# A change to a kernel

A Trainium2 kernel in raw Bass. Each change is traced through the code before it is run; then its result is given, and at the end why.

## The inputs

From the reference program:

~~~python
D_MODEL = 1024
BATCH = 1
SEQ = 512
DEPTH = 1
D_MIX = D_MODEL
D_ATTN = D_MIX // 2
D_LRU = D_MIX - D_ATTN
HEAD_DIM = 64
N_ATTN_HEADS = D_ATTN // HEAD_DIM
N_LRU_BLOCKS = 8
LRU_BLOCK = D_LRU // N_LRU_BLOCKS
CONV_WIDTH = 4
LRU_C = 8.0
Q_BLOCK = 128
N_GROUPS = 4
EXPERTS_PER_GROUP = 4
N_EXPERTS = N_GROUPS * EXPERTS_PER_GROUP
TOP_K_IN_GROUP = 2
D_EXPERT = D_MODEL // 2
LN_EPS = 1e-5
RMS_EPS = 1e-6
NEG_INF = -1e30
DEEPNORM_ALPHA = (2.0 * DEPTH) ** 0.25
DEEPNORM_BETA = (8.0 * DEPTH) ** -0.25
D_IN = 3 * D_ATTN + N_ATTN_HEADS + 2 * D_LRU
_first_inputs = first_inputs
_narrow_inputs = first_inputs
GRID_W = 64
CTX_LEN = 256
NA_HEADS = 8
NA_WIN_R = 8
NA_WIN_C = 16
GQA_HEADS = 8
GQA_KV_HEADS = 2
ROPE_THETA = 10000.0
N_EXPERTS_2 = 32
TOP_K = 4
D_FF = D_MODEL
SWIGLU_LIMIT = 7.0
SWIGLU_ALPHA = 1.702
EXPERT_BLOCK = 128
NORM_EPS = 1e-6
NA_WIDTH = NA_HEADS * HEAD_DIM
GQA_WIDTH = GQA_HEADS * HEAD_DIM
GQA_KV_WIDTH = GQA_KV_HEADS * HEAD_DIM
def setup_inputs(seed=0):
    out = dict(first_inputs(seed))
    for name, value in second_inputs(seed + 1).items():
        if name != "x":
            out[name + "_2"] = value
    return out
def setup_inputs(seed=0):
    import zlib
    import numpy as np
    out = dict(_drawn_inputs(seed))
    spreads = {}
    factors = {'ctx_2': 6.953,
     'c_ctx_2': 2.818,
     'b_mod_2': 8.0,
     'g_pre_mix_2': 8.0,
     'g_post_mix_2': 8.0,
     'g_pre_ffn_2': 8.0,
     'g_post_ffn_2': 28.038,
     'rpb_2': 51.382,
     'g_qnorm_2': 8.0,
     'g_knorm_2': 8.0,
     'b_router_2': 47.466,
     'b_gu_2': 43.319,
     'b_dn_2': 64.0}
    for name, (base, spread) in spreads.items():
        noise = np.random.default_rng([zlib.crc32(name.encode()), seed]).standard_normal(out[name].shape)
        drawn = base * np.exp(spread * noise) if base else spread * noise
        out[name] = __import__('jax').numpy.asarray(drawn.astype(out[name].dtype))
    for name, factor in factors.items():
        out[name] = (out[name] * factor).astype(out[name].dtype)
    return out
~~~

## The kernel

This version passes the check below. Parts that the changes do not touch are left out, as marked.

~~~python
from collections import namedtuple
from contextlib import ExitStack, contextmanager
import concourse.bass as bass
from concourse import mybir
F32 = mybir.dt.float32
F32R = mybir.dt.float32r
I32 = mybir.dt.int32
U32 = mybir.dt.uint32
ALU = mybir.AluOpType
ACT = mybir.ActivationFunctionType
AX = mybir.AxisListType
P = 128
D = 1024
KD = D // P
T = 512
TT = T // P
CTX = 256
TC = CTX // P
HD = 64
NH = 8
DA = 512
ALPHA = 2.0 ** 0.25
# ... lines 23 to 28 stand in the diff
def split3(eng, out, a, b, start, stop):
    eng.matmul(out, a[0], b[0], start=start, stop=False)
    eng.matmul(out, a[0], b[1], start=False, stop=False)
    return eng.matmul(out, a[1], b[0], start=False, stop=stop)
# ... lines 33 to 41 left out
    before = nc.snapshot_sems()
# ... lines 43 to 48 left out
def sems(nc, ctx, prefix, *names):
    return namedtuple("Semaphores", names)(*[nc.alloc_semaphore(name=f"{prefix}_{n}") for n in names])
def stream_sems(nc, ctx, prefix, k, used=None, after=None, offset=0, more_hi=()):
    s = Parts()
# ... lines 53 to 59 stand in the diff
    s.landed = [nc.alloc_semaphore(name=(f"{prefix}_landed{i}")) for i in range(SLOTS)]
    return s
def used_by(s, c, per=0, j=0):
    return s.after[c] if s.after is not None else per * j + (c + 1 + s.offset)
def load_chunk(sp, k, s, src, c, per=0, j=0):
    if per or c >= SLOTS:
        sp.wait_ge(s.chunk_used, used_by(s, c - SLOTS, per, j))
    dst = s.raw[c % SLOTS]
# ... lines 68 to 74 stand in the diff
    if whole:
        act.wait_ge(s.hi_made, per * j + c)
        act.sem_inc(s.hi_made, 1)
        return
    if per or c >= len(s.hi):
        act.wait_ge(s.chunk_used, used_by(s, c - len(s.hi), per, j))
    act.activation(s.hi[c % len(s.hi)], s.raw[c % SLOTS], ACT.Copy).then_inc(s.hi_made, 1)
def make_lo(dve, k, s, c, per=0, j=0, whole=False):
# ... lines 83 to 87 left out
    dve.tensor_tensor(s.lo[c % SLOTS], s.raw[c % SLOTS], s.hi[c % len(s.hi)].bitcast(F32),
                      ALU.subtract).then_inc(s.lo_made, 1)
def chunk_halves(pe, k, s, c, width, per=0, j=0):
    pe.wait_ge(s.lo_made, per * j + c + 1)
    hi = s.hi[c % len(s.hi)].rearrange("p (a b) -> p a b", b=width)
    lo = s.lo[c % SLOTS].rearrange("p (a b) -> p a b", b=width)
    return hi, lo
NBIAS = 6 * KD
COLUMNS = {}
def column_rows(a):
    rows = [("conv_w", a["conv_w"].rearrange("o w (j p) -> (o w j) p", p=P)),
            ("conv_b", a["conv_b"].rearrange("o (j p) -> (o j) p", p=P)),
            ("b_rg", a["b_rg"].rearrange("o (j p) -> (o j) p", p=P)),
            ("b_ig", a["b_ig"].rearrange("o (j p) -> (o j) p", p=P)),
            ("lam", a["lru_lambda"].rearrange("o (j p) -> (o j) p", p=P)),
            ("g_lru", a["g_lru"].rearrange("o (j p) -> (o j) p", p=P)),
# ... lines 104 to 110 left out
    for name, ap in rows:
        COLUMNS[name] = (at, ap.shape[0])
        at += ap.shape[0]
# ... lines 114 to 118 left out
    rows, nrows = column_rows(a)
# ... lines 120 to 124 left out
        block = ctx.enter_context(nc.Block())
        @block.sync
        def _(sp):
            for name, ap in rows:
                at, n = COLUMNS[name]
                sp.dma_start(row_tile[at:at + n, :], ap).then_inc(s.loaded, 16)
            for i, b in enumerate(("b_ada", "b_mod_2")):
                sp.dma_start(bias_tile[i * NBIAS:(i + 1) * NBIAS, :],
                             a[b].rearrange("o (j p) -> (o j) p", p=P)).then_inc(s.loaded, 16)
            sp.dma_start(k.x[:], a["x"].rearrange("o (t p) d -> p (o t) d", p=P)).then_inc(s.x_loaded, 16)
            sp.wait_ge(s.x_loaded, 16)
# ... lines 136 to 159 left out
        def _(pe):
            pe.wait_ge(s.loaded, 16 * (len(rows) + 2))
            pe.wait_ge(s.made, 1)
            pe.transpose(turned, row_tile, k.ident[0:nrows, 0:nrows])
            pe.transpose(bias_turned, bias_tile, k.ident[0:2 * NBIAS, 0:2 * NBIAS]).then_inc(s.turned, 1)
        @block.scalar
        def _(act):
            act.wait_ge(s.copied, 1)
            act.activation(k.silu[:], k.cols[:, COLUMNS["c1"][0]:COLUMNS["c1"][0] + 3 * KD],
                           ACT.Sigmoid).then_inc(s.sig, 1)
        @block.vector
        def _(dve):
            dve.wait_ge(s.turned, 1)
            dve.tensor_copy(k.bias_cols[:], bias_turned)
            dve.tensor_copy(k.cols[:], turned).then_inc(s.copied, 1)
            dve.wait_ge(s.copied, 1)
            dve.wait_ge(s.sig, 1)
            dve.tensor_tensor(k.silu[:], k.silu[:], k.cols[:, COLUMNS["c1"][0]:COLUMNS["c1"][0] + 3 * KD],
                              ALU.mult).then_inc(s.silu, 1)
NQ = 4
NACC = 4
class Modulation:
    def __init__(self, nc, ctx, name, jobs, acc, psum, slots, turns=1):
        self.jobs, self.acc, self.psum, self.slots = jobs, acc, psum, slots
        self.s = sems(nc, ctx, name, "used", "acc", "summed", "put", "stored", "chain")
        self.landed = [nc.alloc_semaphore(name=f"{name}_landed{i}") for i in range(len(slots))]
# ... lines 186 to 193 left out
        self.rows = sum(job[7] is not None for job in jobs)
# ... lines 195 to 197 left out
        for n, ((_, piece), w, _) in enumerate(self.pieces):
# ... lines 199 to 205 left out
    def accumulate(self, k, dve, u):
        for n, q, kk, i in self.steps[u * self.per:(u + 1) * self.per]:
# ... lines 208 to 211 left out
            scale = k.silu[:, KD * cond + 2 * q + kk:KD * cond + 2 * q + kk + 1]
# ... lines 213 to 262 left out
        block = ctx.enter_context(nc.Block())
        @block.sync
        def _(sp):
            m.load(sp)
        @block.vector
        def _(dve):
            m.accumulate(k, dve, 0)
            m.put(k, dve, range(len(jobs)))
        @block.tensor
        def _(pe):
            m.sum(k, pe, range(len(jobs)))
        @block.gpsimd
        def _(pool):
            m.store(pool)
def normalise(nc, k, name, src, ntt, width, dst, centre, eps, gain=None, bias=None, store=None, gate=None):
    halves = width // 512
    with stage(nc) as ctx:
        s = sems(nc, ctx, name, "rows", "chain", "ready", "root", "done", "stored")
# ... lines 281 to 286 left out
        block = ctx.enter_context(nc.Block())
        @block.sync
        def _(sp):
            if gain is not None:
                sp.dma_start(gain_t, gain.partition_broadcast(P)).then_inc(s.rows, 16)
            if bias is not None:
                sp.dma_start(bias_t, bias.partition_broadcast(P)).then_inc(s.rows, 16)
            if gate is not None:
                sp.dma_start(bias_t, gate.partition_broadcast(P)).then_inc(s.rows, 16)
            if store is not None:
                for t in range(ntt):
                    sp.wait_ge(s.done, t + 1)
                    sp.dma_start(store[t], dst[:, t, :]).then_inc(s.stored, 16)
                sp.wait_ge(s.stored, 16 * ntt)
        @block.vector
        def _(dve):
            link = chain(dve, s.chain)
            for t in range(ntt):
# ... lines 305 to 307 left out
            for t in range(ntt):
# ... lines 309 to 317 left out
            if gain is not None:
                dve.wait_ge(s.rows, 16 * (1 + (bias is not None) + (gate is not None)))
            out = src if gate is not None else dst
            if gate is not None:
                link(dve.tensor_tensor(gain_t, gain_t, bias_t, ALU.mult))
            if centre and gain is not None:
                for t in range(ntt):
# ... lines 325 to 328 left out
            for t in range(ntt):
# ... lines 330 to 335 left out
                elif gain is not None:
# ... lines 337 to 341 left out
                    if gate is not None:
# ... lines 343 to 345 left out
                    ins = dve.tensor_scalar(dst[:, t, :], src[:, t, :], rstd[:, t:t + 1], None, ALU.mult)
                ins.then_inc(s.done, 1)
        @block.scalar
# ... lines 349 to 360 stand in the diff
                if i >= 2:
                    pe.wait_ge(s.whole, i - 1)
                for t in range(ntt):
                    ins = pe.transpose(k.psum[:, i % 2, t * P:(t + 1) * P], src[:, t, i * P:(i + 1) * P], k.ident[:])
                ins.then_inc(s.turned, 1)
        @block.scalar
        def _(act):
            for i in range(nk):
                act.wait_ge(s.turned, i + 1)
                if plain is None and i >= 2:
                    act.wait_ge(s.lo, i - 1)
                out = plain[:, i, :] if plain is not None else whole[:, i % 2, :]
                bias = shift[:, i:i + 1] if shift is not None else 0.0
                if shift is not None:
                    ins = act.activation(out, k.psum[:, i % 2, 0:n], ACT.Identity, bias=bias, scale=scale[:, i:i + 1])
                elif scale is not None:
                    ins = act.activation(out, k.psum[:, i % 2, 0:n], ACT.Identity, scale=scale[:, i:i + 1])
                else:
                    ins = act.activation(out, k.psum[:, i % 2, 0:n], ACT.Copy)
                ins.then_inc(s.whole, 1)
                if plain is None:
                    act.wait_ge(s.whole, i + 1)
                    act.activation(hi[:, i, :], whole[:, i % 2, :], ACT.Copy).then_inc(s.hi, 1)
        @block.vector
        def _(dve):
            if plain is None:
                for i in range(nk):
# ... lines 388 to 394 stand in the diff
        for use in ch["uses"]:
            count = use["tokens"] // P if use["kind"] == "T" else ch["width"] // P
            outs += [(n, use, i) for i in range(count)]
    after = [sum(o[0] <= n for o in outs) for n in range(len(chunks))]
    stores = [m for m, (_, use, _) in enumerate(outs) if "store" in use]
    with stage(nc) as ctx:
# ... lines 401 to 406 stand in the diff
            @block.gpsimd
            def _(pool):
                mod.load(pool)
                mod.store(pool)
        @block.sync
        def _(sp):
            for n, ch in enumerate(chunks):
                if n == min(2, len(chunks) - 1):
                    for dst, src in loads:
# ... lines 416 to 422 stand in the diff
                    continue
                eng.wait_ge(s.multiplied, m + 1)
                if m in stores and stores.index(m) >= 4:
# ... lines 426 to 433 left out
        def _(act):
            link = chain(act, s.chain)
            for n in range(min(HI_SLOTS, len(chunks))):
                make_hi(act, k, ss, n)
            for n in range(len(chunks)):
                if not on_dve:
                    empty(act, link, n)
                if n + HI_SLOTS < len(chunks):
                    make_hi(act, k, ss, n + HI_SLOTS)
            for i in range(min(4, len(stores))):
                act.wait_ge(stored[i], 16 * len([x for x in range(len(stores)) if x % 4 == i]))
        @block.vector
        def _(dve):
            link = chain(dve, s.chain)
            for n in range(min(HI_SLOTS, len(chunks))):
                make_lo(dve, k, ss, n)
            if rows is not None or loads:
                dve.wait_ge(s.rows, 16 * (len(loads) + (rows is not None)))
            for n in range(len(chunks)):
                if on_dve:
                    empty(dve, link, n)
                if n + HI_SLOTS < len(chunks):
                    make_lo(dve, k, ss, n + HI_SLOTS)
                if mod is not None:
                    mod.put(k, dve, mod.ready(n - 3))
                    mod.accumulate(k, dve, n)
            if mod is not None:
                for n in range(len(chunks) - 3, len(chunks)):
                    mod.put(k, dve, mod.ready(n))
        @block.tensor
        def _(pe):
            current = None
            for m, (n, use, i) in enumerate(outs):
                ch = chunks[n]
                if n != current:
                    if mod is not None:
                        mod.sum(k, pe, mod.ready(n - 2))
                    w = chunk_halves(pe, k, ss, n, ch["width"])
# ... lines 472 to 474 left out
                nk = ch["src"].shape[1]
# ... lines 476 to 491 left out
def column_chunk(w, first, width=256):
    return w[:, first:first + width].rearrange("(k p) n -> p k n", p=P)
# ... lines 494 to 504 left out
def gates_and_lru(nc, k, a, u, z, cum, t1, t2, t3, t4, xb, gb, xc, r, ig, gl, out):
    NJ = DA // P
    HW = HD
    with stage(nc) as ctx:
# ... lines 509 to 518 left out
        block = ctx.enter_context(nc.Block())
        @block.gpsimd
        def _(pool):
            pool.memset(xb[:, :, 0:3], 0.0)
            pool.memset(w_r, 0.0)
            pool.memset(w_i, 0.0).then_inc(s.zeroed, 1)
        @block.sync
        def _(sp):
            first = 3 * DA
            sp.dma_start(w_f, a["w_in"][0, :, first:first + NH].rearrange("(k p) n -> p k n", p=P),
                         allow_slow_non_contiguous=True).then_inc(s.f_loaded, 16)
            sp.dma_start(b_f, a["b_f"].rearrange("o h -> h o")).then_inc(s.f_loaded, 16)
            sp.wait_ge(s.zeroed, 1)
            for w, t in (("w_rg", w_r), ("w_ig", w_i)):
                for half in range(2):
                    rows = slice(half * HW, (half + 1) * HW)
                    for j in range(NJ):
                        sp.dma_start(t[rows, j, rows], a[w][0, 2 * j + half]).then_inc(s.loaded, 16)
# ... lines 537 to 596 left out
        def _(pe):
            pe.wait_ge(s.split, 2)
            for kk in range(KD):
                ins = split3(pe, k.psum[0:NH, 0, :], (w_hi[:, kk, :], w_lo[:, kk, :]),
                             [x[:, kk, :] for x in u], kk == 0, kk == KD - 1)
            ins.then_inc(s.multiplied, 1)
            pe.wait_ge(s.loaded, 16 * 4 * NJ)
            pe.wait_ge(s.conv, 1)
            pe.wait_ge(s.biased, 1)
            for i, (w, j) in enumerate((w, j) for w in (w_r, w_i) for j in range(NJ)):
                pe.matmul(k.psum[:, i, :], w[:, j, :], xc[:, j, :], start=True, stop=True).then_inc(s.gates, 1)
        @block.scalar
        def _(act):
            act.wait_ge(s.multiplied, 1)
            act.wait_ge(s.f_loaded, 32)
            act.activation(z, k.psum[0:NH, 0, :], ACT.Identity, bias=b_f).then_inc(s.biased, 1)
            act.wait_ge(s.biased, 2)
            act.activation(t1, t1, ACT.Exp, scale=-1.0).then_inc(s.exp, 1)
            act.wait_ge(s.lam, 1)
            act.activation(e, e, ACT.Exp, scale=-1.0).then_inc(s.lam_exp, 1)
# ... lines 617 to 620 left out
            act.activation(flat(gl), flat(gl), ACT.Tanh, scale=0.7978845608028654).then_inc(s.tanh, 1)
# ... lines 622 to 624 left out
            for j in range(NJ):
                act.activation(xc[:, j, :], r[:, j, :], ACT.Tanh, scale=rate[:, j:j + 1]).then_inc(s.tanh_a, 1)
            act.wait_ge(s.tanh_a, NJ)
            for j in range(NJ):
                act.activation(r[:, j, :], r[:, j, :], ACT.Exp, scale=rate[:, j:j + 1]).then_inc(s.tanh_a, 1)
            act.wait_ge(s.variance, 1)
            act.activation(flat(xc), flat(gb), ACT.Sqrt).then_inc(s.root, 1)
def attention(nc, k, name, units, probs, turned, beside=None):
# ... lines 633 to 635 left out
    with stage(nc) as ctx:
# ... lines 637 to 644 left out
        block = ctx.enter_context(nc.Block())
        if m is not None:
            @block.sync
            def _(sp):
                m.load(sp)
            @block.gpsimd
            def _(pool):
                m.store(pool)
# ... lines 653 to 690 left out
        def _(dve):
            link = chain(dve, s.chain)
            def find_max(u):
                dve.wait_ge(s.scored, u + 1)
                if units[u]["bias"] is not None:
                    bias = units[u]["bias"]
                    part = logits[:, u % 2, 0:bias.shape[1]]
# ... lines 698 to 702 left out
            def scale(u):
# ... lines 704 to 711 left out
            for u in range(last + 4):
                if 1 <= u <= last + 1:
                    scale(u - 1)
# ... lines 715 to 723 left out
        def _(act):
# ... lines 725 to 734 left out
            def read_turned(u):
                if u >= 2:
                    act.wait_ge(s.mixed, u - 1)
                for i, (g0, g1) in enumerate(groups[u]):
# ... lines 739 to 741 left out
                                   k.psum[:, 4 + m % 2, 0:(g1 - g0) * P], ACT.Copy).then_inc(s.turned_read, 1)
            for u in range(last + 2):
                if u <= last:
# ... lines 745 to 755 stand in the diff
            flat = lambda t: t.rearrange("p j n -> p (j n)")
            for b, (whole, gain, _, _) in enumerate(branches):
                rstd = k.pair[:, b, :]
                dve.wait_ge(s.summed, b + 1)
                dve.tensor_scalar(rstd, k.psum[:, b, :], 1.0 / DA, 1e-6, ALU.mult, ALU.add).then_inc(s.mean, 1)
            for b, (whole, gain, _, _) in enumerate(branches):
# ... lines 762 to 767 left out
            for b, (whole, _, hi, lo) in enumerate(branches):
                dve.wait_ge(s.hi, b + 1)
                dve.tensor_tensor(flat(lo), flat(whole), flat(hi).bitcast(F32), ALU.subtract)
        @block.tensor
        def _(pe):
            for b in range(len(branches)):
                pe.wait_ge(s.squared, b + 1)
                for j in range(NJ):
                    ins = pe.matmul(k.psum[:, b, :], k.ones[:], squares[b][:, j, :], start=j == 0, stop=j == NJ - 1)
                ins.then_inc(s.summed, 1)
        @block.scalar
        def _(act):
            for b, (whole, _, _, _) in enumerate(branches):
                act.activation(squares[b].rearrange("p j n -> p (j n)"), whole.rearrange("p j n -> p (j n)"),
                               ACT.Square).then_inc(s.squared, 1)
            for b in range(len(branches)):
                act.wait_ge(s.mean, b + 1)
                act.activation(k.pair[:, b, :], k.pair[:, b, :], ACT.Sqrt).then_inc(s.root, 1)
            for b, (whole, _, hi, _) in enumerate(branches):
# ... lines 787 to 797 stand in the diff
                act.activation(flat(hi), flat(whole), ACT.Copy).then_inc(s.hi, 1)
        @block.vector
        def _(dve):
            for i, (whole, hi, lo) in enumerate(tiles):
                dve.wait_ge(s.hi, i + 1)
                dve.tensor_tensor(flat(lo), flat(whole), flat(hi).bitcast(F32), ALU.subtract)
def block_one_mixer(nc, k, a):
    w_1, w_2 = a["w_ada"], a["w_mod_2"]
    g_mix, g_ffn = col(k, "g_mix", 0, KD), col(k, "g_ffn", 0, KD)
    mod, gate = k.mod, k.gate_rows
    modulation(nc, k, "mod1", [(w_1, 0, 0, 0, "plain", mod["sh1"], None, None),
                               (w_1, 0, 1, 0, "plus one", mod["sc1"], None, None)])
    later = [[(w_1, 0, 2, 0, "plus one", mod["gt1"], None, gate[0:1, :]),
             (w_1, 0, 3, 0, "plain", mod["sh2"], None, gate[4:5, :]),
             (w_1, 0, 4, 0, "plus one", mod["sc2"], None, gate[5:6, :]),
             (w_1, 0, 5, 0, "plus one", mod["gt2"], None, gate[1:2, :])],
             [(w_2, 1, 0, 1, "plain", mod["sh1_2"], None, None),
             (w_2, 1, 0, 2, "plain", mod["shc"], None, None),
             (w_2, 1, 1, 1, "gain", mod["sc1_2"], g_mix, None),
             (w_2, 1, 1, 2, "gain", mod["scc"], g_mix, None),
             (w_2, 1, 2, 1, "plain", mod["gt1_2"], None, gate[2:3, :]),
             (w_2, 1, 3, 1, "plain", mod["sh2_2"], None, gate[6:7, :]),
             (w_2, 1, 4, 1, "gain", mod["sc2_2"], g_ffn, gate[7:8, :]),
             (w_2, 1, 5, 1, "plain", mod["gt2_2"], None, gate[3:4, :])]]
    arena = k.arena
    def beside_in(nc, ctx, turns):
        acc = [k.rows[:, 0, :], k.rows[:, 1, :], k.pair[:].rearrange("p a n -> p (a n)"), arena[:, 23060:23060 + D]]
        return Modulation(nc, ctx, "mod1b", later[0], acc, [k.psum[:, b, 0:KD] for b in (4, 5)],
                          [arena[:, CHUNK * i:CHUNK * (i + 1)] for i in range(2)], turns)
    def beside_attention(nc, ctx, turns):
        return Modulation(nc, ctx, "mod2", later[1], [arena[:, 4096 + D * i:4096 + D * (i + 1)] for i in range(NACC)],
                          [k.psum[:, b, 0:KD] for b in (1, 3)], [k.ring[:, i, :] for i in range(SLOTS)], turns)
    def area(first, n, cols, dtype=F32):
        t = (k.arena if dtype is F32 else k.arena_r)[:, first:first + n * cols]
        return t.rearrange("p (a b) -> p a b", a=n)
    xn = area(0, TT, D)
    u = (area(4096, KD, T, F32R), area(8192, KD, T, F32R))
    q, kf, v = area(12288, 4, T), area(14336, 4, T), area(16384, TT, DA)
# ... lines 836 to 842 stand in the diff
        return put
    def put_t(dst, c0):
        def put(act, link, psum, i):
# ... lines 846 to 859 stand in the diff
                  area(6144, 4, T), lru)
    probs, turned, o = area(0, 2, T), area(1024, 2, T), area(2048, 4, T)
    units = []
    for h in range(NH):
        rows, j = slice(HD * (h % 2), HD * (h % 2) + HD), h // 2
        for t in range(TT):
            n = (t + 1) * P
            units.append(dict(
# ... lines 868 to 870 left out
                bias=None, n=n, v=[v[:, g, h * HD:(h + 1) * HD] for g in range(t + 1)],
                out=o[rows, j, t * P:(t + 1) * P]))
    attention(nc, k, "at1", units, probs, turned.rearrange("p b (g n) -> p b g n", n=P), beside_attention)
# ... lines 874 to 880 stand in the diff
    def put(h):
        cols = slice(256 * h, 256 * (h + 1))
        def step(dve, link, psum, i):
            tmp = quarter(k, i)
            link(dve.tensor_tensor(tmp, psum[:, 0:256], gate[:, cols], ALU.mult))
            return dve.scalar_tensor_tensor(out=k.x[:, i, cols], in0=k.x[:, i, cols], scalar=ALPHA,
                                            in1=tmp, op0=ALU.mult, op1=ALU.add)
# ... lines 888 to 894 stand in the diff
    shape[axis] = n
    return ap.broadcast_to(shape)
def route(nc, k, name, u, routers, experts, top, groups):
    E, G = experts, groups
    W = E + G
    R = k.route
    NI = R.max_items + 1
    with stage(nc) as ctx:
# ... lines 903 to 905 left out
        def take(*shape):
            n = 1
            for x in shape:
# ... lines 909 to 911 left out
            if len(shape) == 1:
                return ap
            letters = "abcd"[:len(shape)]
            return ap.rearrange(f"p ({' '.join(letters)}) -> p {' '.join(letters)}",
                                **{x: y for x, y in zip(letters, shape)})
        w, bias, logits = take(KD, W), take(W), take(TT, W)
# ... lines 918 to 928 left out
        block = ctx.enter_context(nc.Block())
        @block.sync
        def _(sp):
            c = 0
            for ws, bs in routers:
                n = ws.shape[1]
                sp.dma_start(w[:, :, c:c + n], ws.rearrange("(k p) n -> p k n", p=P),
                             allow_slow_non_contiguous=True).then_inc(s.loaded, 16)
                sp.dma_start(bias[:, c:c + n], bs.partition_broadcast(P)).then_inc(s.loaded, 16)
                c += n
        @block.tensor
        def _(pe):
            pe.wait_ge(s.loaded, 32 * len(routers))
            for t in range(TT):
                for kk in range(KD):
# ... lines 944 to 960 left out
        def _(act):
            if G:
                act.wait_ge(s.gexp_in, 1)
                act.activation(g_shift, g_shift, ACT.Exp).then_inc(s.gexp, 1)
            act.wait_ge(s.wexp_in, 1)
            act.activation(shifted, shifted, ACT.Exp).then_inc(s.wexp, 1)
# ... lines 967 to 1058 left out
def experts(nc, k, name, m):
    R = k.route
# ... lines 1061 to 1071 left out
    def tiles(n, rounded=False):
# ... lines 1073 to 1077 left out
    gate, sig, prod = (take(512) for _ in range(3))
# ... lines 1079 to 1088 left out
    FIRST = SLOTS
    UP, YB, TB = 0, 4, 6
    with stage(nc) as ctx:
# ... lines 1092 to 1094 left out
        ss = stream_sems(nc, ctx, name, k, offset=FIRST, more_hi=more_hi)
        block = ctx.enter_context(nc.Block())
        PAIRS = (R.max_items - 1) // 2
        def chunks(j, groups, c0):
            return [(c0 + 2 * g + kh, g, kh) for g in range(len(groups)) for kh in range(2)]
        @block.sync
        def _(sp):
            if biased:
                for half in range(2):
                    for b, raw in zip(m.bias, bias_raw):
                        sp.dma_start(raw[32 * half:32 * half + b.shape[0], :], b).then_inc(s.bias, 16)
# ... lines 1106 to 1163 left out
        def _(pe):
# ... lines 1165 to 1181 left out
            def up(p, groups, c0, per, j, before=None):
                for c, g, kh in chunks(j, groups, c0):
# ... lines 1184 to 1198 left out
                    ins.then_inc(ss.chunk_used, 1)
            def down(j, c0, per, jj):
                pe.wait_ge(s.h_lo, jj)
                for q in range(nB):
# ... lines 1203 to 1217 left out
                    ins.then_inc(ss.chunk_used, 1)
# ... lines 1219 to 1247 left out
        def _(act):
# ... lines 1249 to 1260 left out
            def sigmoid(j, half, free=True):
                q = len(A) * j + half
                if m.swiglu:
# ... lines 1264 to 1266 left out
                    act.activation(sig, gate, ACT.Sigmoid, scale=1.702).then_inc(s.sig, 1)
# ... lines 1268 to 1284 left out
            for c in range(nA + nC):
# ... lines 1286 to 1288 left out
                if c == nA + 1 and not m.swiglu:
                    act.wait_ge(ss.chunk_used, FIRST + nA)
# ... lines 1291 to 1293 left out
            with act.Fori(0, PAIRS) as i:
                for p in (1, 2):
                    j = 2 * i + p
                    with act.If(j < n):
                        for l in range(PER):
# ... lines 1299 to 1304 left out
                            if l == nA + 2:
                                if m.swiglu:
                                    sigmoid(j, 0)
                                else:
                                    act.wait_ge(ss.chunk_used, PER * j + (FIRST - nB + nA))
                                    sigmoid(j, 0)
                        act.wait_ge(ss.chunk_used, PER * j + (FIRST + nA))
# ... lines 1312 to 1319 left out
            act.wait_ge(ss.chunk_used, PER * n + FIRST)
            put_y(n - 1)
        @block.vector
        def _(dve):
# ... lines 1324 to 1337 left out
            def clip(j, half, used):
                dve.wait_ge(ss.chunk_used, used + FIRST)
                q = 2 * j + half
                dve.tensor_scalar(gate, k.psum[:, UP + 2 * half, :], 7.0, None, ALU.min).then_inc(s.clipped, 1)
# ... lines 1342 to 1354 left out
            def silu_up(j, used):
                dve.wait_ge(ss.chunk_used, used + FIRST)
# ... lines 1357 to 1360 left out
            dve.sem_inc(ss.chunk_used, FIRST)
# ... lines 1362 to 1425 left out
def combine(nc, k, name, top, y, gate_dram=None):
    R = k.route
# ... lines 1428 to 1430 left out
    gate = k.rows[:, 0, :]
    with stage(nc) as ctx:
        s = sems(nc, ctx, name, "rows", "added", "chain")
        landed_y = [nc.alloc_semaphore(name=(f"{name}_y{i}")) for i in range(NB)]
        block = ctx.enter_context(nc.Block())
        @block.sync
        def _(sp):
            if gate_dram is not None:
                sp.dma_start(gate, gate_dram[0].partition_broadcast(P)).then_inc(s.rows, 16)
            for m in range(TT * top):
                t, r = m // top, m % top
                if m >= NB:
                    sp.wait_ge(s.added, m - NB + 1)
                sp.dma_start(got[:, m % NB, :], y[r * T + t * P:r * T + (t + 1) * P, :]).then_inc(landed_y[m % NB], 16)
# ... lines 1445 to 1465 left out
def moe_inputs(nc, k, name, centre, eps, scale, shift):
    xn = k.arena[:, 0:TT * D].rearrange("p (t d) -> p t d", t=TT)
# ... lines 1468 to 1497 left out
def load_tiles(nc, k, name, loads):
    with stage(nc) as ctx:
        s = sems(nc, ctx, name, "loaded")
        block = ctx.enter_context(nc.Block())
        @block.sync
        def _(sp):
            for dst, src in loads:
                sp.dma_start(dst, src).then_inc(s.loaded, 16)
            sp.wait_ge(s.loaded, 16 * len(loads))
def rotate_heads(nc, k, name, src, heads, ntt, n_rot, gain, scale, outs, scratch, tables):
    n = ntt * heads
    with stage(nc) as ctx:
# ... lines 1510 to 1512 left out
        squares = scratch[:, 64:64 + n * HD].rearrange("p (m d) -> p m d", d=HD)
        cos, sin = tables
        flat = src.rearrange("p t h d -> p (t h) d")
        block = ctx.enter_context(nc.Block())
        @block.sync
        def _(sp):
            sp.dma_start(g, gain.partition_broadcast(P)).then_inc(s.loaded, 16)
        @block.scalar
        def _(act):
            act.wait_ge(s.mean, 1)
            act.activation(rstd, mean, ACT.Sqrt).then_inc(s.root, 1)
# ... lines 1524 to 1554 left out
def neighbour_bias(nc, k, a, table, mask):
    size = NH * RPB_R * RPB_C
    zeros = k.small[0:1, 0:RPB_PAD]
    with stage(nc) as ctx:
        s = sems(nc, ctx, "nb", "zero", "padded", "chain", "masked", "reversed", "read")
        loaded = [nc.alloc_semaphore(name=f"nb_loaded{h}") for h in range(NH)]
        flip = k.pair[:, 0, 0:P]
        span = NDR * GRID_W // 2
        block = ctx.enter_context(nc.Block())
# ... lines 1564 to 1584 left out
        def _(sp):
            sp.wait_ge(s.zero, 1)
            pad = k.rpb_pad.rearrange("(o n) -> o n", o=1)
            sp.dma_start(pad[:, 0:RPB_PAD], zeros).then_inc(s.padded, 16)
            sp.dma_start(pad[:, RPB_PAD + size:], zeros).then_inc(s.padded, 16)
            sp.dma_start(pad[:, RPB_PAD:RPB_PAD + size], a["rpb_2"].rearrange("o h r c -> o (h r c)")).then_inc(s.padded, 16)
            sp.wait_ge(s.padded, 48)
            for h in range(NH):
                for half in range(2):
                    first = RPB_PAD + (h * RPB_R + 1 - half) * RPB_C + WIN_C - 1 - (GRID_W - 1)
                    src = bass.AP(k.rpb_pad.tensor, first, [[1, GRID_W], [RPB_C, NDR], [1, GRID_W]])
                    sp.dma_start(table[64 * (1 - half):64 * (1 - half) + 64, h], src).then_inc(loaded[h], 16)
        @block.tensor
        def _(pe):
            pe.wait_ge(s.masked, 1)
            flat = table.rearrange("p h j c -> p (h j c)")
            for m in range(2 * NH):
                if m % 2 == 0:
                    pe.wait_ge(loaded[m // 2], 32)
                if m >= 4:
                    pe.wait_ge(s.read, m - 3)
                pe.matmul(k.psum[:, m % 4, 0:span], flip, flat[:, m * span:(m + 1) * span],
                          start=True, stop=True).then_inc(s.reversed, 1)
        @block.vector
        def _(dve):
            flat = table.rearrange("p h j c -> p (h j) c")
            rows = NDR // 2
            for m in range(2 * NH):
                dve.wait_ge(s.reversed, m + 1)
                dve.tensor_tensor(flat[:, m * rows:(m + 1) * rows, :],
                                  k.psum[:, m % 4, 0:span].rearrange("p (j c) -> p j c", c=GRID_W),
                                  wide(mask, 1, rows), ALU.add).then_inc(s.read, 1)
def block_two_mixer(nc, k, a):
    def area(first, n, cols, dtype=F32):
        t = (k.arena if dtype is F32 else k.arena_r)[:, first:first + n * cols]
        return t.rearrange("p (a b) -> p a b", a=n)
    xn = area(0, TT, D)
    u = (area(4096, KD, T, F32R), area(8192, KD, T, F32R))
    normalise(nc, k, "n2", k.x, TT, D, xn, False, 1e-6)
    turn(nc, k, "t2", xn, TT, KD, k.mod["sc1_2"], k.mod["sh1_2"], *u)
    ctx_x, ctx_n = area(0, TC, D), area(2048, TC, D)
# ... lines 1626 to 1632 stand in the diff
    def use_f(dst, j0, first, uu, tokens, scale=1.0):
        return dict(kind="F", u=uu, tokens=tokens, put=lambda act, link, psum, i: act.activation(
            dst[:, j0 + i, first:first + tokens], psum[:, 0:tokens], ACT.Copy, scale=scale))
    def use_t(dst, t0, c0, uu, tokens):
        return dict(kind="T", u=uu, tokens=tokens, put=lambda act, link, psum, i: act.activation(
            dst[:, t0 + i, c0:c0 + 256], psum[:, 0:256], ACT.Copy))
    staged = [0]
    def use_gate(branch, c0):
# ... lines 1641 to 1643 left out
        return dict(kind="T", u=u, tokens=T, put=put,
                    store=lambda i: k.branch_gates[branch, i * P:(i + 1) * P, c0:c0 + 256])
    w = a["w_in_2"][0]
    at, chunks = 0, []
    for h in range(2):
        chunks.append((at + 256 * h, [use_f(ka, 2 * h, 0, u, T), use_f(ka, 2 * h, T, uc, CTX)]))
    at += DA
    for h in range(2):
        chunks.append((at + 256 * h, [use_t(va, 0, 256 * h, u, T), use_t(va, TT, 256 * h, uc, CTX)]))
    at += DA
    chunks.append((at, [use_t(kvb, 0, 0, u, T), use_t(kvb, TT, 0, uc, CTX)]))
    at += 2 * KV
    for h in range(2):
        chunks.append((at + 256 * h, [use_f(qa, 2 * h, 0, u, T, HD ** -0.5)]))
    at += DA
    for h in range(2):
        chunks.append((at + 256 * h, [use_t(qb, 0, 256 * h, u, T)]))
    at += DA
# ... lines 1662 to 1668 stand in the diff
    qr, kr = area(4608, TT, DA), area(6656, TT + TC, KV)
    scratch = k.arena[:, 7424:7424 + 4096]
    q_kv = qr.rearrange("p t (m g d) -> p t g m d", m=4, g=2)
    rotate_heads(nc, k, "rq", qb.rearrange("p t (h d) -> p t h d", d=HD), NH, TT, TT, a["g_qnorm_2"][0], HD ** -0.5,
                 [(4 * g, 4, lambda t, g=g: q_kv[:, t, g]) for g in range(2)], scratch, tables)
    kc = area(11520, TT + TC, KV)
    copy_tiles(nc, k, "kc", kc, kvb[:, :, 0:KV])
    rotate_heads(nc, k, "rk", kc.rearrange("p t (h d) -> p t h d", d=HD), 2, TT + TC, TT, a["g_knorm_2"][0], 1.0,
                 [(0, 2, lambda t: kr[:, t, :].rearrange("p (h d) -> p h d", d=HD))], scratch, tables)
    qbt, kbt = area(11520, 4, T), area(13568, 1, KEYS)
    turn(nc, k, "tq", qr, TT, 4, None, None, None, None, plain=qbt)
    turn(nc, k, "tk", kr[:, 0:TT], TT, 1, None, None, None, None, plain=kbt[:, :, 0:T])
    turn(nc, k, "tkc", kr[:, TT:], TC, 1, None, None, None, None, plain=kbt[:, :, T:])
    table = k.arena[:, 4096:4096 + NH * NDR * GRID_W].rearrange("p (h j c) -> p h j c", h=NH, j=NDR)
    neighbour_bias(nc, k, a, table, k.arena[:, 11264:11264 + GRID_W])
    oa, ob = area(14336, 4, T), area(4096, 4, T)
# ... lines 1685 to 1687 left out
    for h in range(NH):
        rows, j = slice(HD * (h % 2), HD * (h % 2) + HD), h // 2
        for t in range(TT):
            q = qa[rows, j, t * P:(t + 1) * P]
            first = NDR - GRID_H - 2 * t
            units.append(dict(
# ... lines 1694 to 1696 left out
                v=[va[:, g, h * HD:(h + 1) * HD] for g in range(TT + TC)], out=oa[rows, j, t * P:(t + 1) * P]))
    attention(nc, k, "na", units, probs, turned)
    units = []
    for h in range(NH):
        kv = h // 4
        rows = slice(HD * kv, HD * kv + HD)
        for t in range(TT):
            q = qbt[rows, h % 4, t * P:(t + 1) * P]
            units.append(dict(
                products=[(slice(0, T), q, kbt[rows, 0, 0:T], True, True),
                          (slice(T, KEYS), q, kbt[rows, 0, T:KEYS], True, True)],
                bias=None, n=KEYS, v=[kvb[:, g, KV + HD * kv:KV + HD * kv + HD] for g in range(TT + TC)],
                out=ob[HD * (h % 2):HD * (h % 2) + HD, h // 2, t * P:(t + 1) * P]))
# ... lines 1710 to 1716 stand in the diff
        def put(dve, link, psum, i):
            out = z[:, i, c0:c0 + 512]
            if branch == 0:
                return dve.tensor_tensor(out, psum, gates[0][:, i, c0:c0 + 512], ALU.mult)
            tmp = k.pair[:, i % 2, :]
            link(dve.tensor_tensor(tmp, psum, gates[1][:, i, c0:c0 + 512], ALU.mult))
            return dve.tensor_tensor(out, out, tmp, ALU.add)
# ... lines 1724 to 1736 stand in the diff
        block = ctx.enter_context(nc.Block())
        @block.vector
        def _(dve):
            dve.tensor_copy(dst, src)
def block_two_moe(nc, k, a, out):
# ... lines 1742 to 1751 left out
    f = k.arena[:, 0:TT * D].rearrange("p (t d) -> p t d", t=TT)
    normalise(nc, k, "n2f", f, TT, D, k.x, False, 1e-6, gain=a["g_post_ffn_2"][0], gate=k.gate_rows[3],
              store=[out[0, t * P:(t + 1) * P, :] for t in range(TT)])
def program(nc, a, out, stop=None, start=None):
    with ExitStack() as ctx:
        def sb(name, shape, dtype=F32):
            return ctx.enter_context(nc.sbuf_tensor("sb_" + name, shape, dtype))
        k = Parts()
        def sb_twice(name, shape):
            at = -(-nc.sbuf_base // 32) * 32
            return sb(name, shape), nc.alloc_sbuf_tensor_at(f"sb_{name}_r", shape, F32R, offset=at)
        k.ring, k.ring_lo = sb_twice("ring", [P, SLOTS, CHUNK])
        k.hi_ring = sb("hi_ring", [P, HI_SLOTS, CHUNK], F32R)
        k.x = sb("x", [P, TT, D])
        k.ident, k.ones, k.before, k.causal = (sb(n, [P, P]) for n in ("ident", "ones", "before", "causal"))
        k.neg_sel = sb("neg_sel", [NH, NH, P])
        k.iota, k.token, k.half_row = sb("iota", [P, P]), sb("token", [P, TT]), sb("half_row", [64, 1])
        k.rows = sb("rows", [P, 2, D])
        k.pair = sb("pair", [P, 2, 512])
        k.small = sb("small", [P, 128])
        k.small_hi, k.small_lo = (sb(n, [P, KD, NH], F32R) for n in ("small_hi", "small_lo"))
        k.cols = sb("cols", [P, column_rows(a)[1]])
        k.bias_cols = sb("bias_cols", [P, 2 * NBIAS])
        k.silu = sb("silu", [P, 3 * KD])
        names = ("sh1", "sc1", "gt1", "sh2", "sc2", "gt2", "shc", "scc", "sh1_2", "sc1_2", "gt1_2", "sh2_2", "sc2_2",
                 "gt2_2")
        mods = sb("mods", [P, len(names), KD])
        k.mod = {n: mods[:, i, :] for i, n in enumerate(names)}
# ... lines 1780 to 1789 left out
        k.gate_rows = nc.dram_tensor("gate_rows", (8, D), F32).ap()
# ... lines 1791 to 1815 left out
~~~

## The check

Each version is built for the chip and then run in the instruction-level simulator with its race detector on. The run must end, and the outputs must be finite and agree with the reference within bounds. A version can fail by a data race, a semaphore race, a deadlock, NaN or inf, wrong values, a read of memory that it has not written, or a refusal by the build. The simulator fills memory that was never written with NaN and refuses most reads of bytes that still belong to an earlier tile.

## Change 1, to the kernel above

~~~diff
--- before.py
+++ after.py
@@ -23,6 +23,7 @@
 NEG = -1e30
 SLOTS = 6
 HI_SLOTS = 3
+AHEAD = 2
 CHUNK = 2048
 ARENA = 24700
 ROUTE_AT = 8192
@@ -53,7 +54,7 @@
     s.hi_made = nc.alloc_semaphore(name=f"{prefix}_hi_made")
     s.lo_made = nc.alloc_semaphore(name=f"{prefix}_lo_made")
     s.chunk_used = used if used is not None else nc.alloc_semaphore(name=(f"{prefix}_chunk_used"))
-    s.after, s.offset = after, offset
+    s.after, s.offset, s.ahead = after, offset, 0
     s.raw = [k.ring[:, i, :] for i in range(SLOTS)]
     s.lo = [k.ring_lo[:, i, :] for i in range(SLOTS)]
     s.hi = [k.hi_ring[:, i, :] for i in range(HI_SLOTS)] + list(more_hi)
@@ -68,7 +69,20 @@
     if len(src.shape) == 3:
         dst = dst.rearrange("p (a b) -> p a b", a=src.shape[1])
     sp.dma_start(dst, src).then_inc(s.landed[c % SLOTS], 16)
+def load_ahead(nc, k, block, name, srcs):
+    if not srcs:
+        return
+    here = nc.alloc_semaphore(name=f"{name}_ahead")
+    @block.sync
+    def _(sp):
+        for i, src in enumerate(srcs):
+            sp.dma_start(k.ring[:, i, :].rearrange("p (a b) -> p a b", a=src.shape[1]), src).then_inc(here, 16)
+        sp.wait_ge(here, 16 * len(srcs))
 def landed(eng, s, c, per=0, j=0):
+    if c < s.ahead:
+        return
+    if c % SLOTS < s.ahead:
+        c -= SLOTS
     eng.wait_ge(s.landed[c % SLOTS], (per // SLOTS) * 16 * j + 16 * (c // SLOTS + 1))
 def make_hi(act, k, s, c, per=0, j=0, whole=False):
     landed(act, s, c, per, j)
@@ -349,12 +363,13 @@
         def _(act):
             act.wait_ge(s.ready, 1)
             act.activation(rstd, inv, ACT.Sqrt).then_inc(s.root, 1)
-def turn(nc, k, name, src, ntt, nk, scale, shift, hi, lo, plain=None):
+def turn(nc, k, name, src, ntt, nk, scale, shift, hi, lo, plain=None, ahead=()):
     n = ntt * P
     with stage(nc) as ctx:
         s = sems(nc, ctx, name, "turned", "whole", "hi", "lo")
         whole = k.pair[:, :, 0:n]
         block = ctx.enter_context(nc.Block())
+        load_ahead(nc, k, block, name, ahead)
         @block.tensor
         def _(pe):
             for i in range(nk):
@@ -388,7 +403,7 @@
                     dve.wait_ge(s.hi, i + 1)
                     dve.tensor_tensor(lo[:, i, :], whole[:, i % 2, :], hi[:, i, :].bitcast(F32),
                                       ALU.subtract).then_inc(s.lo, 1)
-def project(nc, k, name, chunks, on_dve=False, rows=None, loads=(), beside=None):
+def project(nc, k, name, chunks, on_dve=False, rows=None, loads=(), beside=None, ahead=0):
     outs = []
     for n, ch in enumerate(chunks):
         ch["width"] = ch["src"].shape[2]
@@ -401,6 +416,7 @@
         s = sems(nc, ctx, name, "multiplied", "emptied", "chain", "rows")
         stored = [nc.alloc_semaphore(name=f"{name}_stored{i}") for i in range(4)] if stores else []
         ss = stream_sems(nc, ctx, name, k, used=s.multiplied, after=after)
+        ss.ahead = ahead
         mod = beside(nc, ctx, len(chunks)) if beside is not None else None
         block = ctx.enter_context(nc.Block())
         if mod is not None:
@@ -416,7 +432,8 @@
                         sp.dma_start(dst, src).then_inc(s.rows, 16)
                     if rows is not None:
                         sp.dma_start(rows[0], rows[1]).then_inc(s.rows, 16)
-                load_chunk(sp, k, ss, ch["src"], n)
+                if n >= ahead:
+                    load_chunk(sp, k, ss, ch["src"], n)
         def empty(eng, link, n):
             for m, (chunk, use, i) in enumerate(outs):
                 if chunk != n:
@@ -745,11 +762,12 @@
                     exp(u)
                 if u >= 1:
                     read_turned(u - 1)
-def norm_branches(nc, k, name, branches, squares):
+def norm_branches(nc, k, name, branches, squares, ahead=()):
     NJ = DA // P
     with stage(nc) as ctx:
         s = sems(nc, ctx, name, "squared", "summed", "chain", "mean", "root", "whole", "hi")
         block = ctx.enter_context(nc.Block())
+        load_ahead(nc, k, block, name, ahead)
         @block.vector
         def _(dve):
             link = chain(dve, s.chain)
@@ -787,11 +805,12 @@
                 act.wait_ge(s.whole, NJ * (b + 1))
                 act.activation(hi.rearrange("p j n -> p (j n)"), whole.rearrange("p j n -> p (j n)"),
                                ACT.Copy).then_inc(s.hi, 1)
-def split_tiles(nc, k, name, tiles):
+def split_tiles(nc, k, name, tiles, ahead=()):
     with stage(nc) as ctx:
         s = sems(nc, ctx, name, "hi")
         flat = lambda t: t.rearrange("p j n -> p (j n)")
         block = ctx.enter_context(nc.Block())
+        load_ahead(nc, k, block, name, ahead)
         @block.scalar
         def _(act):
             for whole, hi, _ in tiles:
@@ -836,7 +855,9 @@
     xb, gb = area(18432, 4, T + 3), area(20492, 4, T)
     cum = k.arena[0:NH, 22540:22540 + T]
     normalise(nc, k, "n1", k.x, TT, D, xn, True, 1e-5)
-    turn(nc, k, "t1", xn, TT, KD, k.mod["sc1"], k.mod["sh1"], *u)
+    gate0 = 3 * DA + NH
+    turn(nc, k, "t1", xn, TT, KD, k.mod["sc1"], k.mod["sh1"], *u,
+         ahead=[column_chunk(a["w_in"][0], gate0 + 256 * h) for h in range(AHEAD)])
     def put_f(dst, j0, offset=0, scale=1.0):
         def put(act, link, psum, i):
             return act.activation(dst[:, j0 + i, offset:offset + T], psum, ACT.Copy, scale=scale)
@@ -846,14 +867,13 @@
             return act.activation(dst[:, i, c0:c0 + 256], psum[:, 0:256], ACT.Copy)
         return put
     w = a["w_in"][0]
-    gate0 = 3 * DA + NH
     chunks = []
     for first, kind, put in ((gate0, "F", lambda h: put_f(xb, 2 * h, 3)), (gate0 + DA, "F", lambda h: put_f(gb, 2 * h)),
                              (0, "F", lambda h: put_f(q, 2 * h, scale=HD ** -0.5)), (DA, "F", lambda h: put_f(kf, 2 * h)),
                              (2 * DA, "T", lambda h: put_t(v, 256 * h))):
         for h in range(2):
             chunks.append(dict(src=column_chunk(w, first + 256 * h), uses=[dict(kind=kind, u=u, tokens=T, put=put(h))]))
-    project(nc, k, "in1", chunks, beside=beside_in)
+    project(nc, k, "in1", chunks, beside=beside_in, ahead=AHEAD)
     t = [k.pair[0:NH, i, :] for i in range(2)] + [k.arena[0:NH, 23060 + 512 * i:23060 + 512 * (i + 1)] for i in range(3)]
     lru = area(8192, 4, T)
     gates_and_lru(nc, k, a, u, t[0], cum, *t[1:], xb, gb, area(0, 4, T), area(2048, 4, T), area(4096, 4, T),
@@ -874,7 +894,8 @@
     mixed = (area(12288, KD, T, F32R), area(16384, KD, T, F32R))
     norm_branches(nc, k, "nb1", [(o, "g_attn", mixed[0][:, 0:4, :], mixed[1][:, 0:4, :]),
                                  (lru, "g_lru", mixed[0][:, 4:8, :], mixed[1][:, 4:8, :])],
-                  [area(4096, 4, T), area(6144, 4, T)])
+                  [area(4096, 4, T), area(6144, 4, T)],
+                  ahead=[column_chunk(a["w_out"][0], 256 * h) for h in range(AHEAD)])
     out_projection(nc, k, "out1", a["w_out"][0], mixed, k.gate_rows[0:1, :], k.arena[:, 0:D])
     normalise(nc, k, "n1b", k.x, TT, D, k.x, True, 1e-5, gain=a["ln1_g"][0], bias=a["ln1_b"][0])
 def out_projection(nc, k, name, w, mixed, gate_dram, gate):
@@ -888,7 +909,8 @@
         return step
     chunks = [dict(src=column_chunk(w, 256 * h), uses=[dict(kind="T", u=mixed, tokens=T, put=put(h))])
               for h in range(D // 256)]
-    project(nc, k, name, chunks, on_dve=True, rows=(gate, gate_dram[0].partition_broadcast(P)))
+    project(nc, k, name, chunks, on_dve=True, rows=(gate, gate_dram[0].partition_broadcast(P)),
+            ahead=AHEAD)
 def wide(ap, axis, n):
     ap = ap.unsqueeze(axis)
     shape = list(ap.shape)
@@ -1626,7 +1648,8 @@
     uc = (area(12288, KD, CTX, F32R), area(14336, KD, CTX, F32R))
     load_tiles(nc, k, "ctx", [(ctx_x, a["ctx_2"].rearrange("o (t p) d -> p (o t) d", p=P))])
     normalise(nc, k, "n2c", ctx_x, TC, D, ctx_n, False, 1e-6)
-    turn(nc, k, "t2c", ctx_n, TC, KD, k.mod["scc"], k.mod["shc"], *uc)
+    turn(nc, k, "t2c", ctx_n, TC, KD, k.mod["scc"], k.mod["shc"], *uc,
+         ahead=[column_chunk(a["w_in_2"][0], 256 * h) for h in range(AHEAD)])
     KEYS = T + CTX
     ka, va, kvb = area(16384, 4, KEYS), area(19456, TT + TC, DA), area(22528, TT + TC, 2 * KV)
     qa, qb = area(0, 4, T), area(2048, TT, DA)
@@ -1662,7 +1685,7 @@
     for branch in range(2):
         for h in range(4):
             chunks.append((at + branch * D + 256 * h, [use_gate(branch, 256 * h)]))
-    project(nc, k, "in2", [dict(src=column_chunk(w, c), uses=uses) for c, uses in chunks])
+    project(nc, k, "in2", [dict(src=column_chunk(w, c), uses=uses) for c, uses in chunks], ahead=AHEAD)
     tables = [k.arena[:, 4096 + 128 * i:4224 + 128 * i].rearrange("p (t a f) -> p t a f", t=TT, a=2) for i in range(2)]
     load_tiles(nc, k, "rot", [(t, a[n].rearrange("(t p) a f -> p t a f", p=P))
                               for t, n in zip(tables, ("cos_table", "sin_table"))])
@@ -1710,7 +1733,8 @@
     attention(nc, k, "gq", units, probs, turned)
     oat = (area(16384, 4, T, F32R), area(18432, 4, T, F32R))
     obt = (area(20480, 4, T, F32R), area(22528, 4, T, F32R))
-    split_tiles(nc, k, "so", [(oa, *oat), (ob, *obt)])
+    split_tiles(nc, k, "so", [(oa, *oat), (ob, *obt)],
+                ahead=[column_chunk(a["w_out_a_2"][0], 512 * h, 512) for h in range(AHEAD)])
     z = area(0, TT, D)
     gates = [area(4096, TT, D), area(8192, TT, D)]
     def put_z(branch, c0):
@@ -1724,13 +1748,14 @@
         return put
     chunks = [dict(src=column_chunk(a[n][0], c0, 512), uses=[dict(kind="T", u=o, tokens=T, put=put_z(b, c0))])
               for b, (n, o) in enumerate((("w_out_a_2", oat), ("w_out_b_2", obt))) for c0 in (0, 512)]
-    project(nc, k, "mg2", chunks, on_dve=True,
+    project(nc, k, "mg2", chunks, on_dve=True, ahead=AHEAD,
             loads=[(gates[b], k.branch_gates[b].rearrange("(t p) d -> p t d", p=P)) for b in range(2)])
     zt = (area(4096, KD, T, F32R), area(8192, KD, T, F32R))
     y = area(12288, TT, D)
-    turn(nc, k, "tz", z, TT, KD, None, None, *zt)
+    turn(nc, k, "tz", z, TT, KD, None, None, *zt,
+         ahead=[column_chunk(a["w_o_2"][0], 256 * h) for h in range(AHEAD)])
     project(nc, k, "out2", [dict(src=column_chunk(a["w_o_2"][0], 256 * h), uses=[use_t(y, 0, 256 * h, zt, T)])
-                            for h in range(D // 256)])
+                            for h in range(D // 256)], ahead=AHEAD)
     normalise(nc, k, "n2y", y, TT, D, k.x, False, 1e-6, gain=a["g_post_mix_2"][0], gate=k.gate_rows[2])
 def copy_tiles(nc, k, name, dst, src):
     with stage(nc) as ctx:
~~~

### Trace

1. Hunks in order.
   - `AHEAD = 2` is a new constant.
   - `stream_sems` gains `s.ahead = 0`.
   - `load_ahead` is new: a semaphore `{name}_ahead`, DMAs into `k.ring[:, 0..1, :]`, and a wait for 32.
   - `landed` skips the wait for c < ahead and shifts c by 6 for later users of slots 0 and 1.
   - `turn`, `norm_branches` and `split_tiles` gain `ahead=()` and a call to `load_ahead` after the Block is entered.
   - `project` gains `ahead=0`, sets `ss.ahead`, and skips `load_chunk` for n < ahead.
   - Call sites pair up as t1/in1, nb1/out1, t2c/in2, so/mg2 and tz/out2. `gate0` moves above its new use.

2. Are the preloaded bytes the ones that chunks 0 and 1 expect?
   - in1: the first tuple is `(gate0, "F", ...)` with `first + 256 * h`, so chunks 0 and 1 start at gate0 and gate0+256 of `a["w_in"][0]`. The ahead list has the same two.
   - out1: `column_chunk(w, 256 * h)` with w = `a["w_out"][0]`. The list matches.
   - in2: `at` is 0 for the first loop, so columns 0 and 256 of `w_in_2[0]`. It matches.
   - mg2: the outer loop starts with `w_out_a_2` and c0 in (0, 512), width 512. The list has `512 * h, 512`, hence 0 and 512.
   - out2: `w_o_2`, columns 0 and 256.
   All five agree.

3. Shapes. For width 256 and 1024 rows, `(k p) n -> p k n` gives [128, 8, 256] = 2048 columns, which is CHUNK. For mg2 the 512-row weight gives [128, 4, 512] = 2048. `k.ring[:, i, :].rearrange("p (a b) -> p a b", a=src.shape[1])` splits with a = 8 or 4, exactly as `load_chunk` does. Every byte of the slot is written. The DMA goes from DRAM to SBUF, F32 on both sides, issued from sync, so no cast arises.

4. Semaphore values in `project`, for in1 (10 chunks). Slots 0 and 1 get no in-stage DMA for n = 0, 1. Sync issues n = 2..5 unguarded, then n = 6 after `used_by(s, 0)`.
   - c = 0, 1: `c < s.ahead`, no wait.
   - c = 2: slot 2, `16 * (0 + 1)` = 16, first increment of landed[2].
   - c = 6: `6 % 6 = 0 < 2`, so c becomes 0 and the wait is landed[0] >= 16. The only DMA on it so far is n = 6.
   - c = 7: becomes 1, landed[1] >= 16, from n = 7.
   - c = 8: slot 2, 32, after loads n = 2 and 8.
   In in2, the chunk count is 2+2+1+2+2+8 = 17. For c = 12, c becomes 6 and the wait is landed[0] >= 32, met by n = 6 and n = 12. For c = 13 it is landed[1] >= 32. For c = 16, slot 4 is untouched by the shift: 48, from n = 4, 10, 16. No count is off by one turn.

5. Could a shared landed semaphore now be met by the wrong DMA? n = 12 is issued only after chunk 6 is used, and chunk 6 cannot be used before its own landing. One DMA is in flight per slot, as before.

6. The streams in `experts` go through the same function with `s.ahead` at 0. `c < 0` is false for their non-negative chunk numbers, and `c % SLOTS < 0` never holds. Their waits keep the old value.

7. The in-stage reads of slots 0 and 1 now have no semaphore wait in `make_hi`. What orders them behind the DMA? `load_ahead` ends with `sp.wait_ge(here, 16 * len(srcs))`, which is 32 for two DMAs on `here`. The Trainium skill, in its DMA page, states that only the full increment shows all data landed and that two DMAs sharing a semaphore make intermediate values ambiguous. The total of both is awaited, so neither can still be in flight. After that comes the end of the block and the next stage. `load_tiles` has the same form: its only wait is on sync, while its readers sit on other engines in the following stage. The body of `stage` is left out, but that printed dependence shows that the stage boundary joins sync to the others.

8. Are the ring slots free when the early DMA starts?
   - `turn` touches `k.pair`, `k.psum`, src, hi and lo.
   - `split_tiles` touches only its tiles.
   - `norm_branches` shows `k.pair`, `k.psum`, squares and branches. A few vector lines are left out and are not guessed at.
   - Before t1 come mod1 and n1, both earlier stages.
   - Before nb1 comes `at1`, whose Modulation uses all six ring slots as weight buffers. Its DVE reads must finish in that stage for its sums to be put. The boundary separates them from the nb1 DMA.
   - Before tz comes mg2, where PE reads `lo` in the ring. The DVE `empty` of each output follows `eng.wait_ge(s.multiplied, m + 1)`, so the last matmul is complete before DVE leaves the stage.

9. Does anything write slots 0 or 1 between preload and use? `turn` t1 goes straight to in1, with only Python list building between. nb1 goes straight to `out_projection`, so/mg2 and tz/out2 are adjacent, and between t2c and in2 the printed lines only form views and chunk lists. The Modulation beside in1 uses `arena[:, CHUNK * i...]`, not the ring. `ring_lo` aliases the ring, but `make_lo` writes in place only after `hi_made`, as before.

10. `make_lo` has lines left out. If it calls `landed` itself, it gets the same adjusted value. The printed subtract also needs hi, which comes from the act copy of the same slot.

11. Is a second sync function registered anywhere? `turn`, `norm_branches` and `split_tiles` print no `@block.sync` of their own, so `load_ahead` supplies the sole stream. It waits on nothing but its own DMAs, hence no cycle. In `project`, the skipped iterations still run the `n == min(2, len(chunks) - 1)` test. With 4 chunks or more it fires at n = 2, so `s.rows` still gets its increments.

12. The new semaphore is allocated after the Block is entered, unlike the others. `stage` takes `nc.snapshot_sems()` at its start, which precedes this allocation, so a difference against it includes `here`. The cleanup lines are left out. The five names are distinct, and one further semaphore per stage is small.

13. Weighing: contents, shapes, slot counts and wait values all agree for short and long streams. The riskiest access is the unguarded ACT read of ring slot 0 at the start of `project`. It is closed by `sp.wait_ge(here, 16 * len(srcs))` plus the stage boundary on which `load_tiles` already relies. The leftover risk lies in the unseen cleanup of the late semaphore and the unseen lines in `norm_branches`. The forecast is a pass.

Verdict before the run: it passes the check (chance of passing: 90 in 100).

### Result

The version failed with a data race.

~~~text
RaceCondition: Single-core race (core 0)
READ(sb_ring) without proper synchronization with prior op WRITE(sb_ring) that updates e1_landed4 to 16, but this READ only waited on e1_landed4 >= 0. The prior op is SDMA packets on HWDGE queue of SP (qSPDynamicHW) engines 0,1,2,3,4,5,6,7,8,9,10,11,12,13,14,15 (#96 on engine 0).
Prior Instruction I-4208 :  SP DMACopy out=[dt.float32@sb_ring_set+8192:[[12288, 128], [512, 4], [1, 512]], R64[SP_bcreg0_lo:SP_bcreg0_hi]] in=[dt.float32@in_w_e_gate_dram_set:R[SP_tmp_4206][[512, 128], [65536, 4], [1, 512]], R64[SP_bcreg0_lo:SP_bcreg0_hi]] queue=qSPDynamicHW mode=Copy oob_is_err=True cce_op=AluOpType.bypass single_packet=False ant_dge_precooked=True  update:S[e1_landed4]+=16
Current Instruction I-4942 : ACT Activation wait:S[e1_chunk_used]>=R[Activation_tmp_4939] out=[dt.float32r@sb_arena_r_50_set+13314:[[24700, 128], [1, 2048]]] in=[dt.float32@sb_ring_set+8192:[[12288, 128], [1, 2048]], 0, 1, 0] func=ActivationFunctionType.Copy  update:S[e1_hi_made]++1
~~~

## Trying a fix

The message names SP's write of ring slot 4 (+8192 = 4 * CHUNK), which raises `e1_landed4` to 16, and an ACT Copy of that slot that waits only on `e1_chunk_used`; its landed wait is absent. In `make_hi` that wait comes from `landed`. Step 6 takes the chunk numbers of `experts` as non-negative, but a per-item stream, whose c is relative to `per * j`, can name chunks below zero. Likely a left-out call passes c = -2: -2 % 6 = 4, and the old threshold was `(per // SLOTS) * 16 * j + 16 * (-1 + 1)`, a real wait for j >= 1. The added `if c < s.ahead: return` is true for -2 < 0 and drops it. The repair must skip only chunks 0 to ahead - 1. `landed` is the one place shared by every caller; the second test never fires at ahead 0.

~~~diff
--- before.py
+++ after.py
@@ -80,5 +80,5 @@
         sp.wait_ge(here, 16 * len(srcs))
 def landed(eng, s, c, per=0, j=0):
-    if c < s.ahead:
+    if 0 <= c < s.ahead:
         return
     if c % SLOTS < s.ahead:
~~~

With `s.ahead` at 0 the range `0 <= c < 0` is empty, so every stream of `experts` gets its old wait back, negative chunks included. Streams of `project` use only c >= 0 and keep their skip for chunks 0 and 1. No semaphore, count or space changes. The simulation stopped in e1, so t2c/in2, so/mg2 and tz/out2 have yet to run; they repeat the form of in1 and out1, which came earlier without a report. Chance of passing: 93 in 100.

The patched version passed the check.

The run confirms that restoring the landing waits of negative chunk numbers removes the race, and that the paired stages after e1 pass too; the patched version was not run on a chip. It does not confirm c = -2, a guess at a left-out call that the try marks as likely. The patch cures the fault and gives up nothing: chunks 0 and 1 of `project` stay preloaded.

## Why change 1 failed

The deciding rule is in the Trainium skill's DMA page: data has landed only once the full completion increment has arrived. Before the change the floor arithmetic of `landed` gave that wait to negative chunk numbers as well. `chunk_used` counts consumed chunks and says nothing about the new load. A chip could be harmed too, since ACT may copy a ring slot whose load is still in flight.

The trace in hindsight. Step 6 went wrong: "`c < 0` is false for their non-negative chunk numbers". The sign was assumed and never derived.

The printed code points the other way. In the item loop, ACT waits for `PER * j + (FIRST - nB + nA)` before `sigmoid(j, 0)` on the non-swiglu path. With `FIRST` as the offset, item j's first nA chunks are used up at relative count nA - nB, so they begin at -nB. `offset=FIRST` and `dve.sem_inc(ss.chunk_used, FIRST)` do not settle the sign of c, because `used_by` is called with `c - SLOTS`, which is below zero for small non-negative c as well. Since c is relative to `per * j`, a negative c can name a real load. The calls that pass c are left out, so the start at -nB is inferred from the printed waits.

Step 13 weighed "short and long streams" only for `project`. Its statement that the wait values all agree is false for the negative chunk numbers of `experts`, and it placed the leftover risk elsewhere. In step 6 the clause "`c % SLOTS < 0` never holds" stands, but "Their waits keep the old value" is false for the negative chunk numbers. The patched version makes it true.

To carry over. When a shared wait helper gains an early return on an index threshold, work out the index range of every caller, those with the feature off included. A relative index below zero can pass `c < 0` and lose its DMA completion wait.
